# A change to a kernel

A Trainium2 kernel in Tile. Each change is traced through the code before it is run; then its result is given, and at the end why.

## The inputs

From the reference program:

~~~python
D_MODEL = 1024
BATCH = 1
SEQ = 256
DEPTH = 1
GRID_W = 64
CTX_LEN = 256
HEAD_DIM = 64
ROPE_THETA = 10000.0
NORM_EPS = 1e-6
Q_BLOCK = 128
DIFF_HEADS = 4
DIFF_V_DIM = 2 * HEAD_DIM
DIFF_WIDTH = DIFF_HEADS * DIFF_V_DIM
GQA_Q_HEADS = 8
GQA_KV_HEADS = 2
GQA_GROUP = GQA_Q_HEADS // GQA_KV_HEADS
GQA_WIDTH = GQA_Q_HEADS * HEAD_DIM
MIX_WIDTH = DIFF_WIDTH + GQA_WIDTH
GQA_KV_WIDTH = GQA_KV_HEADS * HEAD_DIM
IN_COLS = 3 * DIFF_WIDTH + GQA_WIDTH + 2 * GQA_KV_WIDTH
_IN_SPLITS = (DIFF_WIDTH, 2 * DIFF_WIDTH, 3 * DIFF_WIDTH,
              3 * DIFF_WIDTH + GQA_WIDTH, 3 * DIFF_WIDTH + GQA_WIDTH + GQA_KV_WIDTH)
PEER_HEADS = 8
PEER_N_KEYS = 128
PEER_N_EXPERTS = PEER_N_KEYS * PEER_N_KEYS
PEER_QUERY_DIM = 256
PEER_HALF = PEER_QUERY_DIM // 2
PEER_TOPK = 16
PEER_CHUNK = 128
CONV_WIDTH = 512
CONV_K = 31
HGRN_HEADS = 4
HGRN_DK = 128
HGRN_DV = 128
HGRN_KW = HGRN_HEADS * HGRN_DK
HGRN_VW = HGRN_HEADS * HGRN_DV
CHUNK = 64
MEM_LEN = 256
XA_HEADS = 4
TOP_K = 2
def setup_inputs(seed=0):
    out = dict(first_inputs(seed))
    for name, value in second_inputs(seed + 1).items():
        if name != "x":
            out[name + "_2"] = value
    return out
def setup_inputs(seed=0):
    import zlib
    import numpy as np
    out = dict(_drawn_inputs(seed))
    spreads = {}
    factors = {'norm1_g': 5.014,
     'norm2_g': 5.535,
     'diff_lq1': 8.0,
     'diff_subln_g': 2.946,
     'gqa_q_norm_g': 8.0,
     'gqa_k_norm_g': 8.0,
     'norm_mix_g_2': 3.256,
     'conv_ln_g_2': 25.837,
     'conv_ln_b_2': 28.834,
     'hgrn_onorm_g_2': 7.222,
     'norm_xa_g_2': 8.0,
     'norm_mem_g_2': 4.026,
     'router_group_b_2': 64.0,
     'router_expert_b_2': 29.304,
     'final_norm_g_2': 7.861,
     'diff_lq2': 2.9,
     'conv_b_2': 8.0,
     'norm_ffn_g_2': 8.0,
     'router_group_w_2': 2.99,
     'router_expert_w_2': 2.887,
     'moe_w_gate_2': 2.777}
    for name, (base, spread) in spreads.items():
        noise = np.random.default_rng([zlib.crc32(name.encode()), seed]).standard_normal(out[name].shape)
        drawn = base * np.exp(spread * noise) if base else spread * noise
        out[name] = jnp.asarray(drawn.astype(out[name].dtype))
    for name, factor in factors.items():
        out[name] = (out[name] * factor).astype(out[name].dtype)
    return out
~~~

## The kernel

This version passes the check below. Parts that the changes do not touch are left out, as marked.

~~~python
# ... lines 1 to 4 stand in the diff
from concourse import mybir
F32 = mybir.dt.float32
F32R = mybir.dt.float32r
U32 = mybir.dt.uint32
I32 = mybir.dt.int32
AF = mybir.ActivationFunctionType
ALU = mybir.AluOpType
AX = mybir.AxisListType
PSUM = bass.MemoryType.PSUM
P = 128
D = 1024
T = 256
EPS = 1e-6
BUDGET0 = 1.7
# ... lines 19 to 25 stand in the diff
    tiles = lambda x: np.ascontiguousarray(x.reshape(2, P, -1).transpose(1, 0, 2))
    a["x"] = tiles(f("x")[0])
    a["ctx"] = tiles(f("ctx")[0])
    a["mem"] = tiles(f("mem_2")[0])
    col = lambda v: v.reshape(-1, P).T
    a["cc"] = np.ascontiguousarray(np.concatenate([col(f("c")[0]), col(f("c_ctx"))], 1))
    cols = [
        ("n1", f("norm1_g")[0]), ("n2", f("norm2_g")[0]), ("nmix", f("norm_mix_g_2")[0]),
        ("nxa", f("norm_xa_g_2")[0]), ("nmem", f("norm_mem_g_2")[0]), ("nffn", f("norm_ffn_g_2")[0]),
# ... lines 35 to 38 left out
    a["cols"] = np.ascontiguousarray(np.concatenate([col(v) for _, v in cols], 1))
    rows = [
        ("subln", f("diff_subln_g")[0]), ("qn", f("gqa_q_norm_g")[0]), ("kn", f("gqa_k_norm_g")[0]),
        ("lq1", f("diff_lq1")[0]), ("lq2", f("diff_lq2")[0]), ("lk1", f("diff_lk1")[0]), ("lk2", f("diff_lk2")[0]),
        ("rgb", f("router_group_b_2")[0]), ("reb", f("router_expert_b_2")[0]),
    ]
    a["rows"] = np.ascontiguousarray(np.concatenate([v for _, v in rows])[None])
    a["fin1"] = np.ascontiguousarray(f("final_norm_g")[None])
    a["fin2"] = np.ascontiguousarray(f("final_norm_g_2")[None])
    bm = f("b_mod")[0]
    a["bmod"] = np.stack([bm, np.zeros_like(bm), bm, np.zeros_like(bm)])
    def wn(w):
        k, n = w.shape
# ... lines 52 to 54 left out
    def wt(w):
# ... lines 56 to 92 left out
    for pos in (n // 64, n % 64):
# ... lines 94 to 110 left out
    comb = np.zeros((4, 2 + P), np.float32)
# ... lines 112 to 116 left out
    roff = off([(k, v.size) for k, v in rows])
    return a, coff, roff
class Build:
    def __init__(self, tc, I, out, coff, roff, dbg=None):
        self.tc, self.nc, self.I, self.out = tc, tc.nc, I, out
        self.coff, self.roff, self.dbg = coff, roff, dbg or {}
        self.n = 0
        self.cap = 64
        self.morehi = 0
        self.nsplit = 2
# ... lines 127 to 129 left out
    def uid(self, s):
        self.n += 1
        return f"{s}_{self.n}"
    def ps(self, tag, shape=(P, 512)):
        return self.psum[tag].tile(list(shape), F32, tag=tag, name=self.uid(tag))
    def tl(self, pool, shape, tag, dt=F32, **k):
        return pool.tile(list(shape), dt, tag=tag, name=self.uid(tag), **k)
    def native(self, w, q):
        return (w, q) in NATIVE
    def raw(self, src):
        w = self.tl(self.stream, (P, 1024), "w")
        self.nc.sync.dma_start(w[:], src)
        return w
# ... lines 143 to 154 stand in the diff
        mm(out, hi, xl, start=False, stop=False)
        mm(out, lo, xh, start=False, stop=stop)
    def lin_t(self, src, nchunk, xt, kt=8):
        per = 8 // kt
        for c in range(nchunk):
            hi, lo = self.chunk(src[c])
            hv = hi.rearrange("p (k n) -> p k n", k=kt)
            lv = lo.rearrange("p (k n) -> p k n", k=kt)
            for m in range(per):
                ps = self.ps("t")
                s = slice(m * P, (m + 1) * P)
# ... lines 166 to 168 left out
                yield c * per + m, ps
    def lin_n(self, srcs, xts, n=512):
        outs = [[self.ps("n") for _ in range(2)] for _ in xts]
        kp = 1024 // n
        nk = len(srcs) * kp
        mm = self.nc.tensor.matmul
        for ci, src in enumerate(srcs):
            hi, lo = self.chunk(src)
            for kk in range(kp):
                k = ci * kp + kk
                s = slice(kk * n, (kk + 1) * n)
                for xt, o in zip(xts, outs):
                    for t in range(2):
                        xh = xt[:, k, t * P:(t + 1) * P]
                        xl = xt[:, k, T + t * P:T + (t + 1) * P]
                        mm(o[t][:, 0:n], xh, hi[:, s], start=k == 0, stop=False)
                        mm(o[t][:, 0:n], xh, lo[:, s], start=False, stop=False)
                        mm(o[t][:, 0:n], xl, hi[:, s], start=False, stop=k == nk - 1)
        return outs
    def ln_exp(self):
        self.tc.keep_in_program_order(self.nc.scalar.preload_act_table_set("natural_log_exp_and_others"))
    def rsqrt(self, out, in_, scale):
        self.nc.scalar.activation(out, in_, AF.Sqrt, scale=scale, bias=self.eps[:])
        self.nc.vector.reciprocal(out, out)
    def rstd(self, pool, ss, n, width):
        r = self.tl(pool, (P, n), f"rstd{n}")
        self.rsqrt(r[:], ss, 1.0 / width)
        return r
    def rms_rows(self, pool, x, tag="xn"):
        nc = self.nc
        ss = self.tl(pool, (P, 2), "ss")
        xn = self.tl(pool, (P, 2, D), tag)
        for t in range(2):
            nc.scalar.activation(xn[:, t], x[:, t], AF.Square, accum_out=ss[:, t:t + 1])
        r = self.rstd(pool, ss[:], 2, D)
        for t in range(2):
            nc.vector.tensor_scalar(xn[:, t], x[:, t], r[:, t:t + 1], None, op0=ALU.mult)
        return xn
    def make_xt(self, pool, x, scale=None, bias=None, tag="xt", full=None, xt=None):
        nc = self.nc
        if xt is None:
            xt = self.tl(pool, (P, 8, 2 * T), tag, F32R)
        for kp in range(4):
            ps = self.ps("t")
            for kk in range(2):
                k = 2 * kp + kk
                for t in range(2):
                    nc.tensor.transpose(ps[:, kk * T + t * P:kk * T + (t + 1) * P],
                                        x[:, t, k * P:(k + 1) * P], self.ident[:])
# ... lines 218 to 237 left out
    def softmax_exp(self, pool, ps, n, scale, out):
        nc = self.nc
        m = self.tl(pool, (P, 1), "smm")
        s = self.tl(pool, (P, 1), "sms")
        nc.vector.tensor_reduce(m[:], ps, axis=AX.X, op=ALU.max)
        nc.vector.tensor_scalar(m[:], m[:], -scale, None, op0=ALU.mult)
        nc.scalar.activation(out, ps, AF.Exp, bias=m[:], scale=scale, accum_out=s[:])
        return s
    def run(self):
        tc, nc, I = self.tc, self.nc, self.I
        with ExitStack() as es:
            pool = lambda name, bufs=1, st=es, **k: st.enter_context(
                tc.tile_pool(name=name, bufs=bufs, reuse_waits="tile", **k))
            self.c = pool("const")
            c = self.c
            self.ident = c.tile([P, P], F32, name="ident")
            self.ones = c.tile([P, P], F32, name="ones")
            self.iota = c.tile([P, P], F32, name="iota")
            self.eps = c.tile([P, 1], F32, name="eps")
            ncol = I["cols"].shape[1]
            nrow = I["rows"].shape[1]
            self.cols = c.tile([P, ncol], F32, name="cols")
            self.rows = c.tile([P, nrow], F32, name="rows")
# ... lines 261 to 264 left out
            nc.sync.dma_start(self.cc[:], I["cc"].rearrange("p (a k) -> p a k", a=2))
            self.spill = pool("spill", space=bass.MemoryType.DRAM).tile([P, 7 * D], F32, name="spill")
            self.yctx = es.enter_context(ExitStack())
            with ExitStack() as ab:
                self.xt2 = pool("keepAB", st=ab).tile([P, 8, 2 * T], F32R, name="xt2")
                with ExitStack() as ph:
                    self.phase_a(ph)
                with ExitStack() as ph:
# ... lines 273 to 279 stand in the diff
                self.yctx.close()
# ... lines 281 to 286 stand in the diff
        a, b = self.coff[name]
        return self.cols[:, a:b]
    def row(self, name):
        a, b = self.roff[name]
        return self.rows[:, a:b]
    def phase_a(self, ph):
        tc, nc, I = self.tc, self.nc, self.I
        pool = lambda name, bufs=1, st=ph, **k: st.enter_context(
            tc.tile_pool(name=name, bufs=bufs, reuse_waits="tile", **k))
        a1 = pool("a1")
        a0 = pool("a0", side="right")
        self.psum = {"n": pool("psn", 4, space=PSUM), "t": pool("pst", 3, space=PSUM),
                     "m": pool("psm", 1, space=PSUM)}
        mm = nc.tensor.matmul
        copy = AF.Copy
        early = ExitStack()
        self.nsplit = 4
        self.stream = pool("streamA0", 6, early)
        w2 = pool("workA0", 2, early)
        sc = a1.tile([P, 2, 8], F32, name="sc")
        nc.scalar.activation(sc[:], self.cc[:], AF.Silu)
        self.ln_exp()
        comb = a1.tile([4, 2 + P], F32, name="comb")
# ... lines 310 to 313 left out
        def mod_rows(w2, rows, i):
            for g in (2 * i, 2 * i + 1):
# ... lines 316 to 318 left out
                for q in range(4):
                    hi, lo = self.chunk(I["wmod"][4 * g + q])
# ... lines 321 to 329 left out
        def mod_cols(w2, g, m):
            for h in range(2):
                rows = self.tl(w2, (4, D), "modrows", bufs=1)
# ... lines 333 to 344 left out
        def gate_row(w2, i, g):
            rows = self.tl(w2, (4, D), "modrows", bufs=1)
# ... lines 347 to 352 left out
        def memory():
# ... lines 354 to 360 left out
            for g in range(2):
                po = self.lin_n([I["xv"][4 * g + q] for q in range(4)], [mt])
                for t in range(2):
                    e = self.tl(w2, (P, 512), "kv")
                    nc.scalar.activation(e[:], po[0][t][:], copy)
                    at = 5 * D + t * D + g * 512
# ... lines 367 to 371 left out
        for _ in range(2):
# ... lines 373 to 384 left out
        xn = self.rms_rows(a1, self.x, "o")
# ... lines 386 to 392 left out
        for _ in mods:
            pass
        for _ in kv:
# ... lines 396 to 398 left out
        sc_, bc = scale_of(m1, 1, self.col("n1"), "c1")
        early.close()
        a2 = pool("a2")
        self.nsplit = 3
        self.stream = pool("streamA", 4)
        w2 = pool("workA", 2)
# ... lines 405 to 417 left out
        def head_norm(out, src, nh, gain):
            sq = self.tl(w2, (P, 512), "ropet")
            n = nh * 64
            nc.scalar.activation(sq[:, 0:n], src, AF.Square)
            ss = self.tl(w2, (P, nh), f"hss{nh}")
# ... lines 423 to 437 left out
        gv = a2.tile([P, 4, P], F32, name="gv")
# ... lines 439 to 458 left out
        for t in range(2):
            for i in range(2):
                src = po[i][t]
# ... lines 462 to 483 left out
        a0, _ = self.roff["lq1"]
# ... lines 485 to 553 left out
        for _ in fill:
            pass
        s2, b2 = scale_of(m2, 0, self.col("n2"), "x2")
# ... lines 557 to 567 left out
        xn = self.rms_rows(a1, self.x)
        self.make_xt(w2, xn, s2, b2, xt=self.xt2)
        g2 = self.tl(a2, (P, D), "g1")
        for _ in gate_row(w2, 5, g2):
# ... lines 572 to 574 left out
    def phase_b(self, ph):
        tc, nc, I = self.tc, self.nc, self.I
        def pool(name, bufs=1, st=ph, **k):
            return st.enter_context(tc.tile_pool(name=name, bufs=bufs, reuse_waits="tile", **k))
        mm = nc.tensor.matmul
        copy = AF.Copy
# ... lines 581 to 583 left out
        self.nsplit = 2
        self.morehi = 1
        self.stream = pool("streamB", 3, side="right")
        self.psum = {"n": pool("psyB", 4, self.yctx, space=PSUM), "t": pool("pstB", 2, space=PSUM),
                     "g": pool("psgB", 2, space=PSUM)}
        slots = tp.tile([P, 6, T], F32, name="slots")
        done = {"j": 0, "c": 0}
# ... lines 591 to 726 left out
        routed = 0
# ... lines 728 to 766 left out
    def finish_b(self, y, xn):
        nc, I = self.nc, self.I
        with ExitStack() as st:
            fp = st.enter_context(self.tc.tile_pool(name="fin1", bufs=1, reuse_waits="tile"))
            fin = fp.tile([P, D], F32, name="fin")
# ... lines 772 to 777 left out
            s2 = fp.tile([P, 4], F32, name="s2")
# ... lines 779 to 790 left out
            ss = fp.tile([P, 2, 2], F32, name="ss")
# ... lines 792 to 794 left out
            r1 = fp.tile([P, 2], F32, name="r1")
# ... lines 796 to 811 left out
    def split(self, dst, src, n):
        self.nc.scalar.activation(dst[..., 0:n], src, AF.Copy)
        self.nc.vector.tensor_tensor(dst[..., n:2 * n], src, dst[..., 0:n].bitcast(F32), op=ALU.subtract)
    def mixers(self, ph, xn):
        tc, nc, I = self.tc, self.nc, self.I
        def pool(name, bufs=1, st=ph, **k):
            return st.enter_context(tc.tile_pool(name=name, bufs=bufs, reuse_waits="tile", **k))
        mm = nc.tensor.matmul
        copy = AF.Copy
        c1 = pool("mix")
        w2 = pool("workC", 2)
# ... lines 823 to 829 left out
        a0, _ = self.coff["lb0"]
# ... lines 831 to 839 left out
        big = lambda tag, **k: self.tl(c1, (P, 4, T), tag, **k)
        w2t = lambda g: [I["w2t"][4 * g + i] for i in range(4)]
        kk, lf, qq, cum = big("kk"), big("lf"), big("qq"), big("cum")
        for h, ps in self.lin_t(w2t(0), 4, ht):
# ... lines 844 to 846 left out
        for h, ps in self.lin_t(w2t(1), 4, ht):
# ... lines 848 to 857 left out
        oh = big("oh")
# ... lines 859 to 871 left out
        def recurrence():
# ... lines 873 to 906 left out
            for h in range(4):
                ps = self.ps("h")
                hs = slice(h * P, (h + 1) * P)
# ... lines 910 to 914 left out
            sq, rs = big("lf"), big("kk")
# ... lines 916 to 922 left out
        def convolution():
            acc = ca
            a0, _ = self.coff["cw"]
            b0, _ = self.coff["cb"]
# ... lines 927 to 940 left out
            sq = big("cum")
# ... lines 942 to 977 left out
        for _ in work:
            pass
        nc.scalar.activation(gr[:], gr[:], AF.Silu)
        lg, lbb = self.col("clg"), self.col("clb")
        for h in range(4):
            nc.scalar.activation(ca[:, h], ca[:, h], AF.Silu, scale=lg[:, h:h + 1], bias=lbb[:, h:h + 1])
        nc.vector.scalar_tensor_tensor(oh[:], oh[:], self.col("on"), gr[:], op0=ALU.mult, op1=ALU.mult)
# ... lines 985 to 989 left out
        for m, ps in self.lin_t([I["hwo"][i] for i in range(4)], 4, hx, 4):
            nc.vector.tensor_tensor(sgr[:, m], sgr[:, m], ps[:, 0:T], op=ALU.mult)
        mt = self.tl(c1, (P, 8, 2 * T), "xt", F32R)
        for m, ps in self.lin_t([I["cwo"][i] for i in range(4)], 4, cx, 4):
# ... lines 994 to 998 left out
    def cross(self, ph):
        tc, nc, I = self.tc, self.nc, self.I
        def pool(name, bufs=1, st=ph, **k):
            return st.enter_context(tc.tile_pool(name=name, bufs=bufs, reuse_waits="tile", **k))
        mm = nc.tensor.matmul
        copy = AF.Copy
        c1 = pool("xa")
        w2 = pool("workX", 2)
# ... lines 1007 to 1011 left out
        xn = self.rms_rows(c1, self.x)
        xt = self.make_xt(c1, xn, self.col("nxa"), tag="xt")
        qT = c1.tile([P, 8, T], F32, name="qT")
        for m, ps in self.lin_t(I["xq"], 8, xt):
            nc.scalar.activation(qT[:, m], ps[:, 0:T], copy)
        ot = self.tl(c1, (P, 8, 2 * T), "xt", F32R)
        for h in range(4):
            pT = self.tl(w2, (P, 2, T), "pT")
            for t in range(2):
                ps = self.ps("t")
                ts = slice(t * P, (t + 1) * P)
# ... lines 1023 to 1025 left out
                s = self.softmax_exp(w2, ps[:, 0:T], T, 1.0 / 16, p[:])
                nc.vector.reciprocal(s[:], s[:])
                nc.vector.tensor_scalar(p[:], p[:], s[:], None, op0=ALU.mult)
                pt = self.ps("t")
                for kt in range(2):
                    nc.tensor.transpose(pt[:, kt * P:(kt + 1) * P], p[:, kt * P:(kt + 1) * P], self.ident[:])
                nc.scalar.activation(pT[:, :, ts], pt[:, 0:T].rearrange("p (k n) -> p k n", k=2), copy)
            for i in range(2):
# ... lines 1034 to 1037 left out
                self.split(ot[:, m], ps[:, 0:T], T)
        self.add_rows(I["xo"], ot)
        self.dump("xx", self.x[:])
    def moe(self, ph):
        tc, nc, I = self.tc, self.nc, self.I
        def pool(name, bufs=1, st=ph, **k):
            return st.enter_context(tc.tile_pool(name=name, bufs=bufs, reuse_waits="tile", **k))
        mm = nc.tensor.matmul
# ... lines 1046 to 1283 stand in the diff
    from concourse.bass_utils import run_bass_kernel_spmd
    nc = bacc.Bacc("TRN2", target_bir_lowering=False, num_devices=1)
# ... lines 1286 to 1292 stand in the diff
    return np.ascontiguousarray(y.transpose(1, 0, 2).reshape(1, T, D))
~~~

## The check

Each version is built for the chip and then run in the instruction-level simulator with its race detector on. The run must end, and the outputs must be finite and agree with the reference within bounds. A version can fail by a data race, a semaphore race, a deadlock, NaN or inf, wrong values, a read of memory that it has not written, or a refusal by the build. The simulator fills memory that was never written with NaN and refuses most reads of bytes that still belong to an earlier tile. Tile gives a tile its slot at its first write; tiles of one tag take their slots in the order in which the code first writes them, while other ready work may be reordered; a deadlock over slots is found when the kernel is built.

## Change 1, to the kernel above

~~~diff
--- before.py
+++ after.py
@@ -1,4 +1,4 @@
-import math
+import itertools
 from contextlib import ExitStack
 import numpy as np
 import concourse.bass as bass
@@ -19,7 +19,17 @@
 BUDGET1 = 1.5
 ON_ACT = ((4,1),(3,0))
 PUMP = 1.5
-NATIVE = {("mg", 3), ("mu", 3)}
+STREAM_C = 9
+STREAM_D = 11
+NSPLIT_D = 4
+MORE_D = 1
+XG = 6
+EVERY = 1
+EARLY = 1
+AHEAD = (3, 2)
+LAT = (1, 2, 4, 3, 4, 0, 1)
+MANUAL = {mybir.EngineType.PE, mybir.EngineType.Activation, mybir.EngineType.DVE}
+NATIVE = {("mg", 3)}
 def lay_out(inp):
     a = {}
     f = lambda n: np.asarray(inp[n])
@@ -143,12 +153,16 @@
     def chunk(self, src):
         return self.split_chunk(self.raw(src))
     def split_chunk(self, w):
-        nc = self.nc
+        hi = self.high(w)
+        return hi, self.low(w, hi)
+    def high(self, w):
         hi = self.tl(self.stream, (P, 1024), "hi", F32R, bufs=self.nsplit + self.morehi)
+        self.nc.scalar.activation(hi[:], w[:], AF.Copy)
+        return hi
+    def low(self, w, hi):
         lo = self.tl(self.stream, (P, 1024), "lo", F32R, bufs=self.nsplit)
-        nc.scalar.activation(hi[:], w[:], AF.Copy)
-        nc.vector.tensor_tensor(lo[:], w[:], hi[:].bitcast(F32), op=ALU.subtract)
-        return hi, lo
+        self.nc.vector.tensor_tensor(lo[:], w[:], hi[:].bitcast(F32), op=ALU.subtract)
+        return lo
     def mm3(self, out, hi, lo, xh, xl, start, stop):
         mm = self.nc.tensor.matmul
         mm(out, hi, xh, start=start, stop=False)
@@ -273,7 +287,8 @@
                     y = self.phase_b(ph)
             self.x = pool("x").tile([P, 2, D], F32, name="x")
             self.nsplit, self.morehi = 3, 0
-            self.stream = pool("streamC", 9)
+            stream = ExitStack()
+            self.stream = pool("streamC", STREAM_C, stream, side="right")
             with ExitStack() as ph:
                 xn = pool("xn1", st=ph).tile([P, 2, D], F32, name="xn1")
                 self.finish_b(y, xn)
@@ -281,6 +296,9 @@
                 self.mixers(ph, xn)
             with ExitStack() as ph:
                 self.cross(ph)
+            stream.close()
+            self.nsplit, self.morehi = NSPLIT_D, MORE_D
+            self.stream = pool("streamD", STREAM_D, side="right")
             with ExitStack() as ph:
                 self.moe(ph)
     def col(self, name):
@@ -1046,238 +1064,313 @@
         copy = AF.Copy
         E, C, GE = 32, self.cap, 4
         c1 = pool("moe")
+        r1 = pool("router")
         w2 = pool("workD", 2)
+        big = pool("slots")
         self.psum = {"t": pool("pstD", 2, space=PSUM), "g": pool("psgD", 2, space=PSUM),
                      "f": pool("psfD", 2, space=PSUM), "d": pool("psdD", 2, space=PSUM)}
+        rw = r1.tile([P, 8, 36], F32, name="rw")
+        nc.gpsimd.dma_start(rw[:], I["rw"])
+        nf = self.tl(self.stream, (P, D), "w")
+        nc.gpsimd.dma_start(nf[:], I["nffn"].to_broadcast([P, D]))
+        tri = r1.tile([P, P], F32, name="tri")
+        nc.gpsimd.dma_start(tri[:], I["tri"])
+        fold = c1.tile([P, P], F32, name="fold")
+        nc.gpsimd.dma_start(fold[:], I["fold"])
         th = c1.tile([P, 2, D], F32R, name="th")
         tlo = c1.tile([P, 2, D], F32R, name="tlo")
         pos = c1.tile([P, 2, E], F32, name="pos")
         comb = c1.tile([P, 2, E], F32, name="comb")
         extra = c1.tile([P, 1], I32, name="extra")
-        fold = c1.tile([P, P], F32, name="fold")
-        nc.gpsimd.dma_start(fold[:], I["fold"])
-        with ExitStack() as rs:
-            r1 = pool("router", 1, rs)
-            nf = r1.tile([P, D], F32, name="nf")
-            nc.gpsimd.dma_start(nf[:], I["nffn"].to_broadcast([P, D]))
-            rw = r1.tile([P, 8, 36], F32, name="rw")
-            nc.gpsimd.dma_start(rw[:], I["rw"])
-            tri = r1.tile([P, P], F32, name="tri")
-            nc.gpsimd.dma_start(tri[:], I["tri"])
-            xn = self.rms_rows(r1, self.x)
+        nc.vector.tensor_tensor(rw[:], rw[:], self.col("nffn").unsqueeze(2).to_broadcast([P, 8, 36]), op=ALU.mult)
+        tT = [self.tl(big, (P, GE, T), "back", bufs=2) for _ in range(2)]
+        for kp in range(4):
+            ps = self.ps("t")
+            for kk in range(2):
+                k = 2 * kp + kk
+                for t in range(2):
+                    nc.tensor.transpose(ps[:, kk * T + t * P:kk * T + (t + 1) * P],
+                                        self.x[:, t, k * P:(k + 1) * P], self.ident[:])
+            nc.scalar.activation(tT[kp // 2][:, 2 * (kp % 2):2 * (kp % 2) + 2],
+                                 ps[:].rearrange("p (k n) -> p k n", k=2), copy)
+        pl = self.ps("f")
+        for t in range(2):
+            for k in range(8):
+                mm(pl[:, 64 * t:64 * t + 36], tT[k // GE][:, k % GE, t * P:(t + 1) * P], rw[:, k], start=k == 0, stop=k == 7)
+        ss = r1.tile([P, 2], F32, name="ss")
+        sq = self.tl(big, (P, 2, D), "ol")
+        for t in range(2):
+            nc.scalar.activation(sq[:, t], self.x[:, t], AF.Square, accum_out=ss[:, t:t + 1])
+        r = self.rstd(r1, ss[:], 2, D)
+        self.ln_exp()
+        tile = lambda name, *shape, dt=F32: r1.tile([P, 2, *shape], dt, name=name)
+        bc = lambda ap, n: ap.unsqueeze(2).to_broadcast([P, 2, n])
+        dve = nc.vector
+        a0, _ = self.roff["rgb"]
+        lg = tile("lg", 36)
+        for t in range(2):
+            dve.scalar_tensor_tensor(lg[:, t], pl[:, 64 * t:64 * t + 36], r[:, t:t + 1], self.rows[:, a0:a0 + 36],
+                                     op0=ALU.mult, op1=ALU.add)
+        def best(p, src, name):
+            m, s = tile(name + "m"), tile(name + "s")
+            n = src.shape[-1]
+            dve.tensor_reduce(m[:], src, axis=AX.X, op=ALU.max)
+            dve.tensor_tensor(p[:, :, 0:n], src, bc(m[:], n), op=ALU.subtract)
+            nc.scalar.activation(p[:, :, 0:n], p[:, :, 0:n], AF.Exp)
+            dve.tensor_reduce(s[:], p[:, :, 0:n], axis=AX.X, op=ALU.add)
+            dve.reciprocal(s[:], s[:])
+            dve.tensor_tensor(p[:, :, 0:n], p[:, :, 0:n], bc(s[:], n), op=ALU.mult)
+            v, i, f = tile(name + "v", 8), tile(name + "i", 8, dt=U32), tile(name + "f", 8)
             for t in range(2):
-                nc.vector.tensor_tensor(xn[:, t], xn[:, t], nf[:], op=ALU.mult)
-            nc.scalar.activation(th[:], xn[:], copy)
-            nc.vector.tensor_tensor(tlo[:], xn[:], th[:].bitcast(F32), op=ALU.subtract)
-            tT = r1.tile([P, 8, T], F32, name="tT")
-            for kp in range(4):
-                ps = self.ps("t")
-                for kk in range(2):
-                    k = 2 * kp + kk
-                    for t in range(2):
-                        nc.tensor.transpose(ps[:, kk * T + t * P:kk * T + (t + 1) * P],
-                                            xn[:, t, k * P:(k + 1) * P], self.ident[:])
-                nc.scalar.activation(tT[:, 2 * kp:2 * kp + 2], ps[:].rearrange("p (k n) -> p k n", k=2), copy)
-            mask = r1.tile([P, 2, E], F32, name="mask")
-            a0, _ = self.roff["rgb"]
+                dve.max(v[:, t], p[:, t])
+                dve.max_index(i[:, t], v[:, t], p[:, t])
+            dve.tensor_copy(f[:], i[:])
+            return v, f
+        pr, ep = tile("pr", 8), tile("ep", 8)
+        dve.memset(pr[:], -1.0)
+        gv, gf = best(pr, lg[:, :, 0:4], "g")
+        gm = tile("gm", 4)
+        el = tile("el", 8)
+        eg = tile("eg", 8, 4)
+        dve.tensor_tensor(gm[:], self.iota[:, 0:4].unsqueeze(1).to_broadcast([P, 2, 4]),
+                          gf[:, :, 0:1].to_broadcast([P, 2, 4]), op=ALU.is_equal)
+        for t in range(2):
+            dve.tensor_tensor(eg[:, t], lg[:, t, 4:36].rearrange("p (g j) -> p j g", g=4),
+                              gm[:, t].unsqueeze(1).to_broadcast([P, 8, 4]), op=ALU.mult)
+        dve.tensor_reduce(el[:], eg[:], axis=AX.X, op=ALU.add)
+        ev, ef = best(ep, el[:], "e")
+        dve.scalar_tensor_tensor(ef[:, :, 0:2], gf[:, :, 0:1].to_broadcast([P, 2, 2]), 8.0, ef[:, :, 0:2],
+                                 op0=ALU.mult, op1=ALU.add)
+        oh2 = tile("oh2", 2, E)
+        mask = tile("mask", E)
+        for t in range(2):
+            dve.tensor_tensor(oh2[:, t], self.iota[:, 0:E].unsqueeze(1).to_broadcast([P, 2, E]),
+                              ef[:, t, 0:2].unsqueeze(2).to_broadcast([P, 2, E]), op=ALU.is_equal)
+        dve.tensor_tensor(mask[:], oh2[:, :, 0], oh2[:, :, 1], op=ALU.add)
+        ps = self.ps("f")
+        mm(ps[:, 0:E], tri[:], mask[:, 0], start=True, stop=True)
+        mm(ps[:, E:2 * E], tri[:], mask[:, 1], start=True, stop=False)
+        mm(ps[:, E:2 * E], self.ones[:], mask[:, 0], start=False, stop=True)
+        mm(ps[:, 2 * E:3 * E], self.ones[:], mask[:, 0], start=True, stop=False)
+        mm(ps[:, 2 * E:3 * E], self.ones[:], mask[:, 1], start=False, stop=True)
+        tf = self.tl(big, (P, 2, D), "oh")
+        for t in range(2):
+            dve.scalar_tensor_tensor(tf[:, t], self.x[:, t], r[:, t:t + 1], nf[:], op0=ALU.mult, op1=ALU.mult)
+            nc.scalar.activation(th[:, t], tf[:, t], copy)
+            dve.tensor_tensor(tlo[:, t], tf[:, t], th[:, t].bitcast(F32), op=ALU.subtract)
+        dve.scalar_tensor_tensor(pos[:], ps[:, 0:2 * E].rearrange("p (t e) -> p t e", t=2), 1.0, mask[:],
+                                 op0=ALU.add, op1=ALU.mult)
+        dve.tensor_scalar(pos[:], pos[:], -1.0, None, op0=ALU.add)
+        def weights():
+            es, wt = tile("es"), tile("wt", 2)
+            dve.tensor_tensor(es[:], ev[:, :, 0], ev[:, :, 1], op=ALU.add)
+            dve.reciprocal(es[:], es[:])
+            dve.tensor_tensor(es[:], es[:], gv[:, :, 0], op=ALU.mult)
+            dve.tensor_tensor(wt[:], ev[:, :, 0:2], bc(es[:], 2), op=ALU.mult)
             for t in range(2):
-                ps = self.ps("t")
-                for k in range(8):
-                    mm(ps[:, 0:36], tT[:, k, t * P:(t + 1) * P], rw[:, k], start=k == 0, stop=k == 7)
-                lg = self.tl(r1, (P, 36), "lg")
-                nc.vector.tensor_tensor(lg[:], ps[:, 0:36], self.rows[:, a0:a0 + 36], op=ALU.add)
-                pr = self.tl(r1, (P, 8), "pr")
-                nc.vector.memset(pr[:], -1.0)
-                s = self.softmax_exp(r1, lg[:, 0:4], 4, 1.0, pr[:, 0:4])
-                nc.vector.reciprocal(s[:], s[:])
-                nc.vector.tensor_scalar(pr[:, 0:4], pr[:, 0:4], s[:], None, op0=ALU.mult)
-                gv = self.tl(r1, (P, 8), "gv")
-                gi = self.tl(r1, (P, 8), "gi", U32)
-                gf = self.tl(r1, (P, 8), "gf")
-                nc.vector.max(gv[:], pr[:])
-                nc.vector.max_index(gi[:], gv[:], pr[:])
-                nc.vector.tensor_copy(gf[:], gi[:])
-                gm = self.tl(r1, (P, 4), "gm")
-                nc.vector.tensor_scalar(gm[:], self.iota[:, 0:4], gf[:, 0:1], None, op0=ALU.is_equal)
-                el = self.tl(r1, (P, 8), "el")
-                nc.vector.tensor_scalar(el[:], lg[:, 4:12], gm[:, 0:1], None, op0=ALU.mult)
-                for g in range(1, 4):
-                    nc.vector.scalar_tensor_tensor(el[:], lg[:, 4 + 8 * g:12 + 8 * g], gm[:, g:g + 1], el[:],
-                                                   op0=ALU.mult, op1=ALU.add)
-                ep = self.tl(r1, (P, 8), "ep")
-                s = self.softmax_exp(r1, el[:], 8, 1.0, ep[:])
-                nc.vector.reciprocal(s[:], s[:])
-                nc.vector.tensor_scalar(ep[:], ep[:], s[:], None, op0=ALU.mult)
-                ev = self.tl(r1, (P, 8), "ev")
-                ei = self.tl(r1, (P, 8), "ei", U32)
-                ef = self.tl(r1, (P, 8), "ef")
-                nc.vector.max(ev[:], ep[:])
-                nc.vector.max_index(ei[:], ev[:], ep[:])
-                nc.vector.tensor_copy(ef[:], ei[:])
-                es = self.tl(r1, (P, 1), "es")
-                wt = self.tl(r1, (P, 2), "wt")
-                nc.vector.tensor_tensor(es[:], ev[:, 0:1], ev[:, 1:2], op=ALU.add)
-                nc.vector.reciprocal(es[:], es[:])
-                nc.vector.tensor_scalar(wt[:], ev[:, 0:2], es[:], gv[:, 0:1], op0=ALU.mult, op1=ALU.mult)
-                nc.vector.tensor_scalar(gf[:, 0:1], gf[:, 0:1], 8.0, None, op0=ALU.mult)
-                nc.vector.tensor_scalar(ef[:, 0:2], ef[:, 0:2], gf[:, 0:1], None, op0=ALU.add)
-                oh = self.tl(r1, (P, 2, E), "oh")
-                for i in range(2):
-                    nc.vector.tensor_scalar(oh[:, i], self.iota[:, 0:E], ef[:, i:i + 1], None, op0=ALU.is_equal)
-                nc.vector.tensor_tensor(mask[:, t], oh[:, 0], oh[:, 1], op=ALU.add)
-                nc.vector.tensor_scalar(comb[:, t], oh[:, 0], wt[:, 0:1], None, op0=ALU.mult)
-                nc.vector.scalar_tensor_tensor(comb[:, t], oh[:, 1], wt[:, 1:2], comb[:, t], op0=ALU.mult, op1=ALU.add)
-            ps = self.ps("t")
-            mm(ps[:, 0:E], tri[:], mask[:, 0], start=True, stop=True)
-            mm(ps[:, E:2 * E], tri[:], mask[:, 1], start=True, stop=False)
-            mm(ps[:, E:2 * E], self.ones[:], mask[:, 0], start=False, stop=True)
-            mm(ps[:, 2 * E:3 * E], self.ones[:], mask[:, 0], start=True, stop=False)
-            mm(ps[:, 2 * E:3 * E], self.ones[:], mask[:, 1], start=False, stop=True)
-            nc.vector.scalar_tensor_tensor(pos[:], ps[:, 0:2 * E].rearrange("p (t e) -> p t e", t=2), 1.0, mask[:],
-                                           op0=ALU.add, op1=ALU.mult)
-            nc.vector.tensor_scalar(pos[:], pos[:], -1.0, None, op0=ALU.add)
+                dve.tensor_tensor(oh2[:, t], oh2[:, t], wt[:, t].unsqueeze(2).to_broadcast([P, 2, E]), op=ALU.mult)
+            dve.tensor_tensor(comb[:], oh2[:, :, 0], oh2[:, :, 1], op=ALU.add)
             mx = r1.tile([P, 1], F32, name="mx")
-            nc.vector.tensor_reduce(mx[:], ps[:, 2 * E:3 * E], axis=AX.X, op=ALU.max)
-            nc.vector.tensor_scalar(mx[:], mx[:], -1.0, None, op0=ALU.add)
-            nc.vector.tensor_copy(extra[:], mx[:])
-            nc.vector.tensor_scalar(extra[:], extra[:], C.bit_length() - 1, None, op0=ALU.arith_shift_right)
+            dve.tensor_reduce(mx[:], ps[:, 2 * E:3 * E], axis=AX.X, op=ALU.max)
+            dve.tensor_scalar(mx[:], mx[:], -1.0, None, op0=ALU.add)
+            dve.tensor_copy(extra[:], mx[:])
+            dve.tensor_scalar(extra[:], extra[:], C.bit_length() - 1, None, op0=ALU.arith_shift_right)
             self.dump("combw", comb[:])
             self.dump("pos", pos[:])
-        big = pool("slots")
-        def round_():
-            sel = self.tl(big, (P, 2, E, 64), "sel", F32R)
-            wr = self.tl(big, (P, E, 64), "wr")
-            for t in range(2):
-                nc.vector.tensor_tensor(sel[:, t], pos[:, t].unsqueeze(2).to_broadcast([P, E, 64]),
-                                        self.iota[:, 0:64].unsqueeze(1).to_broadcast([P, E, 64]), op=ALU.is_equal)
-            if C < 64:
-                for t in range(2):
-                    nc.vector.memset(sel[:, t, :, C:].bitcast(F32), 0.0)
-            for g in range(4):
-                es = slice(8 * g, 8 * g + 8)
-                ps = self.ps("t")
-                for t in range(2):
-                    sw = self.tl(w2, (P, 8, 64), "sw")
-                    nc.vector.tensor_tensor(sw[:], sel[:, t, es].bitcast(F32),
-                                            comb[:, t, es].unsqueeze(2).to_broadcast([P, 8, 64]), op=ALU.mult)
-                    mm(ps[:], self.ones[:], sw[:].rearrange("p e s -> p (e s)"), start=t == 0, stop=t == 1)
-                nc.scalar.activation(wr[:, es], ps[:].rearrange("p (e s) -> p e s", e=8), copy)
+        NX = XG
+        def round_(first):
+            xg = self.tl(big, (P, 8, NX, 2, 64), "xg", F32R)
+            routed = {}
             def gather(g):
                 es = slice(GE * g, GE * g + GE)
-                xg = self.tl(big, (P, 8, GE, 2, 64), "xg", F32R, bufs=2)
+                sel = self.tl(w2, (P, 2, GE, 64), "sel", F32R)
+                for t in range(2):
+                    nc.vector.tensor_tensor(sel[:, t], pos[:, t, es].unsqueeze(2).to_broadcast([P, GE, 64]),
+                                            self.iota[:, 0:64].unsqueeze(1).to_broadcast([P, GE, 64]), op=ALU.is_equal)
+                    if C < 64:
+                        nc.vector.memset(sel[:, t, :, C:].bitcast(F32), 0.0)
+                yield
                 for k in range(8):
                     ps = self.ps("t")
                     ks = slice(k * P, (k + 1) * P)
                     for i, src in enumerate((th, tlo)):
                         for t in range(2):
                             mm(ps[:, i * 256:(i + 1) * 256], src[:, t, ks],
-                               sel[:, t, es].rearrange("p e s -> p (e s)"), start=t == 0, stop=t == 1)
+                               sel[:, t].rearrange("p e s -> p (e s)"), start=t == 0, stop=t == 1)
                     v = ps[:].rearrange("p (i e s) -> p e i s", i=2, e=GE)
-                    nc.scalar.activation(xg[:, k], v, copy)
+                    yield
+                    e0 = 0
+                    while e0 < GE:
+                        at = (GE * g + e0) % NX
+                        n = min(GE - e0, NX - at)
+                        nc.scalar.activation(xg[:, k, at:at + n], v[:, e0:e0 + n], copy)
+                        e0 += n
+                if first and g == 0:
+                    weights()
                 back = self.tl(big, (P, GE, T), "back", F32R, bufs=2)
                 for e in range(GE):
                     s2 = self.tl(w2, (P, 2, 2, 64), "s2")
-                    nc.vector.tensor_copy(s2[:], sel[:, :, GE * g + e].bitcast(F32).unsqueeze(2).to_broadcast([P, 2, 2, 64]))
+                    nc.vector.tensor_copy(s2[:], sel[:, :, e].bitcast(F32).unsqueeze(2).to_broadcast([P, 2, 2, 64]))
+                    yield
                     ps = self.ps("t")
                     for t in range(2):
                         nc.tensor.transpose(ps[:, t * P:(t + 1) * P], s2[:, t].rearrange("p i s -> p (i s)"), self.ident[:])
+                    yield
                     nc.scalar.activation(back[:, e], ps[:, 0:T], copy)
-                return xg, back
-            def product(out, st, src, native, cols_, first, last):
-                if native:
-                    w = self.raw(src)
-                    parts = [w]
-                else:
-                    parts = self.split_chunk(self.raw(src))
-                for kk, st_ in enumerate(st):
-                    for i, o in enumerate(out):
-                        s = cols_(kk, i)
-                        for pi, p in enumerate(parts):
-                            f0, l0 = first and kk == 0 and pi == 0, last and kk == len(st) - 1 and pi == len(parts) - 1
-                            mm(o[:], st_.bitcast(F32) if native else st_, p[:, s], start=f0, stop=l0)
-            def enter(e, xg):
-                hs = []
-                for w in ("mg", "mu"):
-                    ps = self.ps("g")
-                    for q in range(4):
-                        st = [xg[:, 2 * q + kk, e % GE].rearrange("p i s -> p (i s)") for kk in range(2)]
-                        product([ps], st, I[w][e, q], self.native(w, q), lambda kk, i: slice(kk * 512, (kk + 1) * 512),
-                                q == 0, q == 3)
-                    h = self.tl(w2, (P, 512), "h" + w)
-                    nc.scalar.activation(h[:], ps[:], copy)
-                    hs.append(h)
-                return hs
-            def middle(e, hs):
-                fs = []
-                for h in hs:
-                    pf = self.ps("f")
-                    for m in range(4):
-                        mm(pf[:, m * P:(m + 1) * P], h[:, m * P:(m + 1) * P], fold[:], start=True, stop=True)
-                    fs.append(pf[:].rearrange("p (m i s) -> p m i s", m=4, i=2)[:, :, 0])
-                sg = self.tl(w2, (P, 4, 64), "sg")
-                nc.scalar.activation(sg[:], fs[0], AF.Silu)
-                nc.vector.tensor_tensor(sg[:], sg[:], fs[1], op=ALU.mult)
-                nc.vector.tensor_tensor(sg[:], sg[:], wr[:, e].unsqueeze(1).to_broadcast([P, 4, 64]), op=ALU.mult)
-                hT = self.tl(w2, (P, 4, 2 * 64), "hT", F32R)
-                self.split(hT[:], sg[:], 64)
-                return hT
-            def leave(e, hT, oh, ol):
-                pd = [self.ps("d") for _ in range(2)]
-                for k in range(4):
-                    product(pd, [hT[:, k]], I["md"][e, k], self.native("md", k),
-                            lambda kk, i: slice(i * 512, (i + 1) * 512), k == 0, k == 3)
-                ei = e % GE
-                for h in range(2):
-                    s = slice(h * 512, (h + 1) * 512)
-                    nc.scalar.activation(oh[:, ei, s], pd[h][:], copy)
-                    nc.vector.tensor_tensor(ol[:, ei, s], pd[h][:], oh[:, ei, s].bitcast(F32), op=ALU.subtract)
-            def combine(back, oh, ol):
+                sws = []
+                for t in range(2):
+                    sw = self.tl(w2, (P, GE, 64), "sw")
+                    nc.vector.tensor_tensor(sw[:], sel[:, t].bitcast(F32),
+                                            comb[:, t, es].unsqueeze(2).to_broadcast([P, GE, 64]), op=ALU.mult)
+                    sws.append(sw[:].rearrange("p e s -> p (e s)"))
+                yield
+                ps = self.ps("t")
+                for t in range(2):
+                    mm(ps[:, 0:256], self.ones[:], sws[t], start=t == 0, stop=t == 1)
+                yield
+                wr = self.tl(w2, (P, GE, 64), "wr")
+                nc.scalar.activation(wr[:], ps[:, 0:256].rearrange("p (e s) -> p e s", e=GE), copy)
+                routed[g] = wr, back
+            def combine(back, some):
+                oh, ol = outs
                 for t in range(2):
                     for h in range(2):
                         s = slice(h * 512, (h + 1) * 512)
                         ps = self.ps("t")
-                        for ei in range(GE):
+                        for ei in some:
                             st = back[:, ei, t * P:(t + 1) * P]
-                            mm(ps[:], st, oh[:, ei, s], start=ei == 0, stop=False)
-                            mm(ps[:], st, ol[:, ei, s], start=False, stop=ei == GE - 1)
+                            mm(ps[:], st, oh[:, ei, s], start=ei == some[0], stop=False)
+                            mm(ps[:], st, ol[:, ei, s], start=False, stop=ei == some[-1])
+                            yield
                         nc.vector.tensor_tensor(self.x[:, t, s], self.x[:, t, s], ps[:], op=ALU.add)
-            nxt = gather(0)
-            pend = None
-            for e in range(E + 1):
-                if e < E:
-                    if e % GE == 0:
-                        xg, back = nxt
-                    hs = enter(e, xg)
-                if e % GE == 2 and e + GE < E:
-                    nxt = gather(e // GE + 1)
-                if pend is not None:
-                    pe, hT, bk = pend
-                    if pe % GE == 0:
-                        oh = self.tl(big, (P, GE, D), "oh", F32R)
-                        ol = self.tl(big, (P, GE, D), "ol", F32R)
-                    leave(pe, hT, oh, ol)
-                if e < E:
-                    hT = middle(e, hs)
-                if pend is not None and pe % GE == GE - 1:
-                    combine(bk, oh, ol)
-                pend = (e, hT, back)
-        round_()
+            order = [(w, i, q) for e in range(E + 1) for w, i in (("mg", e), ("mu", e), ("md", e - 1))
+                     if 0 <= i < E for q in range(4)]
+            ready, due, beside, count = [], [], [], itertools.count()
+            def later(n, fn):
+                due.append((len(done) + n, next(count), fn))
+            done = []
+            def ahead(n):
+                while len(ready) < min(n + AHEAD[0] + 1, len(order)):
+                    w, e, q = order[len(ready)]
+                    raw = self.raw(I[w][e, q])
+                    ready.append([raw] if (w, q) in NATIVE else [raw, self.high(raw)])
+                for r in ready[max(0, n - 1):n + AHEAD[1] + 1]:
+                    if len(r) == 2:
+                        r.append(self.low(*r))
+            def rate(n):
+                if not beside:
+                    return 0
+                if beside[0].__name__ == "combine":
+                    return 2 if e < E else 3
+                return n % EVERY == 0
+            def product(out, st, rows, first, last):
+                n = len(done)
+                for d in sorted(d for d in due if d[0] <= n):
+                    due.remove(d)
+                    d[2]()
+                ahead(n)
+                parts = ready[n]
+                native = len(parts) == 1
+                parts = parts[1:] or parts
+                for kk, st_ in enumerate(st):
+                    for i, o in enumerate(out):
+                        s = slice((kk if rows else i) * 512, (kk if rows else i) * 512 + 512)
+                        for pi, p in enumerate(parts):
+                            mm(o[:], st_.bitcast(F32) if native else st_, p[:, s], start=first and kk == 0 and pi == 0,
+                               stop=last and kk == len(st) - 1 and pi == len(parts) - 1)
+                done.append(n)
+                for _ in range(rate(n)):
+                    while beside and next(beside[0], done) is done:
+                        beside.pop(0)
+            def enter(e, wr):
+                hT = self.tl(w2, (P, 4, 2 * 64), "hT", F32R)
+                sg = self.tl(w2, (P, 4, 64), "sg")
+                pf = []
+                def fold_(h):
+                    p = self.ps("f")
+                    for m in range(4):
+                        mm(p[:, m * P:(m + 1) * P], h[:, m * P:(m + 1) * P], fold[:], start=True, stop=True)
+                    pf.append(p[:].rearrange("p (m i s) -> p m i s", m=4, i=2)[:, :, 0])
+                def gate():
+                    nc.vector.tensor_tensor(sg[:], sg[:], pf[1], op=ALU.mult)
+                    nc.vector.tensor_tensor(sg[:], sg[:], wr[:, e % GE].unsqueeze(1).to_broadcast([P, 4, 64]), op=ALU.mult)
+                for w in ("mg", "mu"):
+                    ps = self.ps("g")
+                    for q in range(4):
+                        st = [xg[:, 2 * q + kk, e % NX].rearrange("p i s -> p (i s)") for kk in range(2)]
+                        product([ps], st, True, q == 0, q == 3)
+                    h = self.tl(w2, (P, 512), "h" + w, bufs=1)
+                    later(LAT[0], lambda h=h, ps=ps: nc.scalar.activation(h[:], ps[:], copy))
+                    later(LAT[1], lambda h=h: fold_(h))
+                    if w == "mg":
+                        later(LAT[2], lambda: nc.scalar.activation(sg[:], pf[0], AF.Silu))
+                later(LAT[3], gate)
+                later(LAT[4], lambda: self.split(hT[:], sg[:], 64))
+                return hT
+            outs = []
+            def leave(e, hT):
+                pd = [self.ps("d") for _ in range(2)]
+                for k in range(4):
+                    product(pd, [hT[:, k]], False, k == 0, k == 3)
+                def out(h):
+                    if e % GE == 0 and h == 0:
+                        assert all(b.__name__ != "combine" for b in beside)
+                        outs[:] = [self.tl(big, (P, GE, D), n, F32R) for n in ("oh", "ol")]
+                    oh, ol = outs
+                    s = slice(h * 512, (h + 1) * 512)
+                    nc.scalar.activation(oh[:, e % GE, s], pd[h][:], copy)
+                    nc.vector.tensor_tensor(ol[:, e % GE, s], pd[h][:], oh[:, e % GE, s].bitcast(F32), op=ALU.subtract)
+                later(LAT[5], lambda: out(0))
+                later(LAT[6], lambda: out(1))
+            def flush():
+                while due:
+                    d = min(due)
+                    due.remove(d)
+                    d[2]()
+                for b in beside:
+                    for _ in b:
+                        pass
+                beside.clear()
+            for _ in gather(0):
+                pass
+            with tc.manual_schedule(engines=MANUAL):
+                pend = None
+                for e in range(E + 1):
+                    if e < E:
+                        if e % GE == 0:
+                            assert e // GE in routed
+                            wr, back = routed[e // GE]
+                        hT = enter(e, wr)
+                        if e % GE == EARLY and e + GE < E:
+                            beside.append(gather(e // GE + 1))
+                    if pend is not None:
+                        pe, hp, bk = pend
+                        leave(pe, hp)
+                        some = {E - 3: range(GE - 2), E - 2: [GE - 2]}.get(pe, range(GE) if pe % GE == GE - 1 else None)
+                        if some and e < E:
+                            later(LAT[6], lambda bk=bk, some=some: beside.append(combine(bk, some)))
+                    if e < E:
+                        pend = (e, hT, back)
+                flush()
+                for _ in combine(bk, [GE - 1]):
+                    pass
+        round_(True)
         n = nc.values_load(extra[0:1, 0:1], min_val=0, max_val=T // C,
                            skip_runtime_bounds_check_because="a count of at most 256 tokens, shifted")
         with tc.For_i(0, n):
             nc.vector.tensor_scalar(pos[:], pos[:], float(-C), None, op0=ALU.add)
-            round_()
+            round_(False)
         self.dump("xf", self.x[:])
-        fin = self.tl(big, (P, D), "wr")
+        fin = self.tl(self.stream, (P, D), "w")
         nc.gpsimd.dma_start(fin[:], I["fin2"].to_broadcast([P, D]))
-        xn = self.tl(big, (P, 2, D), "sel")
+        xn = self.tl(big, (P, 2, D), "oh")
         ss = c1.tile([P, 2], F32, name="ssf")
         for t in range(2):
             nc.scalar.activation(xn[:, t], self.x[:, t], AF.Square, accum_out=ss[:, t:t + 1])
         r = self.rstd(c1, ss[:], 2, D)
         for t in range(2):
             nc.vector.scalar_tensor_tensor(xn[:, t], self.x[:, t], r[:, t:t + 1], fin[:], op0=ALU.mult, op1=ALU.mult)
-        nc.sync.dma_start(self.out, xn[:])
+            nc.sync.dma_start(self.out[:, t], xn[:, t])
 def kernel(**inputs):
     import concourse.bacc as bacc
     import concourse.tile as tile
@@ -1286,7 +1379,7 @@
     arrays, coff, roff = lay_out(inputs)
     I = {n: nc.dram_tensor(n, a.shape, F32, kind="ExternalInput").ap() for n, a in arrays.items()}
     out = nc.dram_tensor("out", (P, 2, D), F32, kind="ExternalOutput").ap()
-    with tile.TileContext(nc) as tc:
+    with tile.TileContext(nc, schedule_with_timeline_sim=True) as tc:
         Build(tc, I, out, coff, roff).run()
     r = run_bass_kernel_spmd(nc, [arrays], core_ids=[0])
     y = np.asarray(r.results[0]["out"])
~~~

### Trace

1. Hunks in diff order.
 - Import: `math` becomes `itertools`.
 - Constants: ring depths, latencies, and `NATIVE` shrinks to ("mg", 3).
 - `split_chunk` is cut into `high` and `low`, with the same tags "hi" and "lo".
 - `run`: streamC moves to side="right" in its own stack. It closes before `moe`, and streamD opens with 11 "w", 5 "hi" and 4 "lo".
 - `moe`: the router handles both token tiles at once in `r1`. The sums of the matmul take raw x, with gain in `rw` and `r` applied later.
 - `round_`: `xg` becomes a ring of six experts. `gather` and `combine` become generators pumped by `product`, and ACT/DVE work is deferred through `later`. PE, ACT and DVE sit under `manual_schedule`.
 - The tail reuses "w" and "oh" and stores per t. TileContext gains an option.

2. Import. Does anything still call `math`? No printed line does, including the whole removed router. Lines 485 to 553 and others are left out, so this stays unproved.

3. Streams. streamC is closed after `cross`, before streamD opens on the same side, and the phase B right-hand pool has ended with `ph`. `self.stream` is replaced before `moe` uses it. The stack order holds.

4. Space in `moe`, KiB per partition.
 - streamD: 44+20+16 = 80.
 - slots: xg 8·6·2·64·4 = 24, oh 16, ol 16, back 8, so 64.
 - workD: sel 4, s2 2, sw 2, wr 2, hT 4, sg 2, hmg+hmu 4, so 20.
 - moe: th and tlo 16 plus about 1.5. router: about 4. x: 8.
 - The sum is near 194, plus constants of a few KiB from the printed names. About 208 is usable by the Trainium skill's SBUF page. The constants in lines 261 to 264 are unseen, but some 10 KiB remain.
 - PSUM: 2+2+2+2 = 8 banks, which is exact.

5. Router algebra. `rw` is multiplied by `self.col("nffn")`, whose layout [p,k] = v[128k+p] matches tT chunk k, and "nffn" is in `cols`. Then `pl * r + rows` gives the old logits. `pl` holds columns 0:36 and 64:100, and group t=0 is complete before t=1 starts, so clearing has_written over the bank does no harm (the PSUM page says bits are cleared, not data). `eg[:, t]` is [P,8,4] from "p (g j) -> p j g", masked by `gm` over g and reduced over g to [P,2,8]. `pr` is filled with -1 before columns 0:4 are written, so `max` sees eight defined values. `wt` = ev·gv/(ev0+ev1), as before. Each DVE operation takes at most one PSUM tensor (`pl`, `ps`).

6. Names. `best(..., "g")` makes "gm", and later `tile("gm", 4)` repeats it; "es" repeats likewise in `weights`. If a shared name means a shared slot with bufs=1, is the earlier tile dead? The first "gm" is last read by the subtract, and the first "es" by the normalising multiply. Both precede the second writes, so sharing would only add a wait.

7. Reused tags. tT takes both "back" slots; its last readers are the `pl` matmuls, ahead of gather(0)'s back. `sq` in "ol" and `tf` in "oh" are dead before `outs` is made. `ps` in "f" is last read by `mx` in `weights()`, called inside gather(0), before any fold. `comb` is written there before `sw` reads it.

8. Ring of six. gather(1) is appended after enter(1) has emitted its matmuls. Experts 4,5 go to slots 4,5, and 6,7 to slots 0,1, whose readers 0 and 1 are already emitted. gather(2): experts 8,9 to slots 2,3 (old 2,3, done), and 10,11 to 4,5 (old 4,5, read by enter(4) and enter(5), done). The split `n = min(GE - e0, NX - at)` gives 2+2 at `at`=4. The hazard closes by program order, with tracked dependencies.

9. Is `routed` filled in time? A gather has 19 yields, so 20 nexts. gather(1) has leave(0), enter(2), leave(1), enter(3) = 24 products. For later groups, let N be the first product of enter(4g+1). combine is appended at N+1 and takes 16 nexts by N+8, at two each. At N+9 it ends and gather makes two steps, finishing at N+27. enter(4g+4) starts at N+36, so both the assert and the data are met.

10. The assert in `out`. leave(4g) spans N+8..N+11 and out(0) is due at N+12; combine left at N+9. It holds, and oh/ol readers are all emitted before new tiles replace them.

11. Latencies, enter(e) at N. mg copy N+5, fold N+6, Silu N+8; mu copy N+9, fold N+10, gate N+11, split N+12. leave(e) normally runs at N+20. For e=31 it runs at N+12, and dues run before the product, so hT is written just before its first reader. "g", "f", "hmg" and "hmu" are each read before their next writer at N+12, N+18, N+17 and N+21.

12. Does "d" deadlock at the tail? leave(30) holds both banks. out(0) is due at product 380, out(1) at 381. Product 380 of leave(31) already writes the new pd[1], so PE waits there for a release that ACT and DVE give by instructions emitted later. A cycle needs something on ACT or DVE before out(1) that waits on later PE work. The pump after product 380 would be such a place. combine for experts 28,29 was appended at 369 and needs 9 nexts at rate 2, so it ended by 373. combine(30) is appended at 381 after out(1), by its counter. `beside` is thus empty at 380. ACT and DVE reach out(1) freely, and PE only stalls. No cycle arises provided the manual order is per engine.

13. `ahead`. At n it emits high to n+3 and low to n+2. hi with 5 slots needs product n-2 released, and lo with 4 needs n-2 too; both are emitted. `order` (mg, mu, md e-1) matches the calls: 384 entries, and the min guards the end. A native entry has length 1, so `parts[1:] or parts` picks the raw tile, and others give [hi, lo].

14. Combines at the end. Experts 28,29 by `range(2)`, 30 by `[2]`, 31 by the closing `[GE - 1]`, each once. start uses `some[0]` and stop `some[-1]`. Groups stay open across yields, but only one generator runs at a time and other matmuls use other banks. flush runs out(0) and out(1) of 31 first. `rate` reads the loop's own `e`, set by then.

15. Second round and store. In the For_i only `pos` changes; comb, th and tlo live in `c1`, and sel is rebuilt per group. `fin` in "w" and `xn` in "oh" follow all readers. `self.out[:, t]` covers both t.

16. Weighing. No certain fault appears. Residual risks are a hidden use of `math`, the unseen constants, and a builder view of the late "d" release in step 12. The riskiest new access is the write of `xg[:, k, at:at + n]` over experts six behind, closed by `if e % GE == EARLY` standing after `enter(e, wr)`. The forecast is a pass.

Verdict before the run: it passes the check (chance of passing: 77 in 100).

### Result

The version passed the check.

## Why change 1 passed

A near version deadlocked:

~~~text
DeadlockException: Deadlock detected!
Tile w_4625_21374 (needed by I-21270, BassTileLoopBlock from kernel.py::1363) is waiting for a slot of tag 'w' of pool 'streamD' (bufs=11); only 1 of that tag's slots is held (by w_4598_21261), but this control-flow block can't start until as many are free as its body uses.
If the tiles on a line above must be live at the same time, raise bufs= for their tag or give some of them another tag.
  line 1384, in kernel: with tile.TileContext(nc, schedule_with_timeline_sim=True) as tc:
~~~

From that version to this one (the hunks that bear on the fault; 3 others are left out):

~~~diff
--- before.py
+++ after.py
@@ -1357,6 +1356,4 @@
                     pass
         round_(True)
-        fin = self.tl(self.stream, (P, D), "w")
-        nc.gpsimd.dma_start(fin[:], I["fin2"].to_broadcast([P, D]))
         n = nc.values_load(extra[0:1, 0:1], min_val=0, max_val=T // C,
                            skip_runtime_bounds_check_because="a count of at most 256 tokens, shifted")
@@ -1365,5 +1362,6 @@
             round_(False)
         self.dump("xf", self.x[:])
-        self.sqrt_set()
+        fin = self.tl(self.stream, (P, D), "w")
+        nc.gpsimd.dma_start(fin[:], I["fin2"].to_broadcast([P, D]))
         xn = self.tl(big, (P, 2, D), "oh")
         ss = c1.tile([P, 2], F32, name="ssf")
~~~

The tight place is the "w" ring of `streamD` around `tc.For_i(0, n)`. The body calls `round_(False)`, which emits 384 raw chunks through a ring of `STREAM_D = 11` slots. The message gives the rule: the control-flow block cannot start until as many slots are free as its body uses. No tile that is live across the loop and that its body does not use may therefore sit in "w".

The near version put `fin = self.tl(self.stream, (P, D), "w")` and its DMA between `round_(True)` and the loop, while its reader, the last `scalar_tensor_tensor`, comes after the loop. The message reports one held slot, by w_4598_21261, with bufs=11. That tile is `fin`: by the counter in `uid`, the body's first raw chunk, w_4625, comes 27 names after w_4598, and the 26 names between are those of `xg`, of `gather(0)` and of the first three tiles of `enter(0)`, so w_4598 is the last tile made before the body. The loop waits for the slot, and the slot is freed only by an instruction after the loop. The passing version first writes `fin` after the loop, so the loop can have all 11 slots.

The other non-weight user of "w" in `moe`, `nf`, is last read by the `tf` product before `round_(True)`, so it is dead by the loop. `fold`, `th`, `tlo`, `pos` and `comb` cross the loop but lie in pool `moe`, outside the ring. The near failure was found while building, so no program of it reached a chip. The passing version on a chip: not run.

The trace in hindsight. The forecast was right, but no step tests the loop's need for free slots. Step 15 comes nearest: it says `fin` follows all readers, without the rule that makes this position necessary. Step 9 is false in "leave(0), enter(2), leave(1), enter(3) = 24 products": leave(2) also precedes enter(4), so there are 28, against 20 nexts; its conclusion stands. Step 15's "only `pos` changes" holds for the routing inputs alone, since `combine` also adds to `self.x` in the loop; this does no harm. The recounts of steps 4, 11, 12 and 13 hold: 80, 64 and 20 KiB, products 369, 380 and 381, and 384 entries. The result settles the doubts on `math`, on the unseen constants' space and on the late "d" release as far as the build and the simulator go. Steps 2 and 4 rested on left-out lines, and step 12 on an assumed per-engine manual order.

To carry over. When a tile in a ring shared with a Tile loop body is first written before the loop and read after it, check that the body can still get every slot it uses, or give the tile another tag; here the body needed all 11 "w" slots, so `fin`, as long as it sat in "w", had to be first written after `tc.For_i`.
